# A change to a kernel

A Trainium2 kernel in raw Bass. Each change is traced through the code before it is run; then its result is given, and at the end why.

## The inputs

From the reference program:

~~~python
D_MODEL = 1024
BATCH = 1
SEQ = 512
DEPTH = 2
GRID_W = 64
CTX_LEN = 256
HEAD_DIM = 64
NA_HEADS = 8
NA_WIN_H = 8
NA_WIN_W = 16
GQA_Q_HEADS = 8
GQA_KV_HEADS = 2
GQA_REP = GQA_Q_HEADS // GQA_KV_HEADS
NA_WIDTH = NA_HEADS * HEAD_DIM
GQA_Q_WIDTH = GQA_Q_HEADS * HEAD_DIM
GQA_KV_WIDTH = GQA_KV_HEADS * HEAD_DIM
IN_SIZES = (NA_WIDTH, NA_WIDTH, NA_WIDTH, GQA_Q_WIDTH, GQA_KV_WIDTH, GQA_KV_WIDTH, D_MODEL, D_MODEL)
IN_COLS = sum(IN_SIZES)
IN_SPLITS = tuple(int(v) for v in np.cumsum(IN_SIZES)[:-1])
D_FF = -(-(8 * D_MODEL) // (3 * 256)) * 256
Q_BLOCK = 128
ROPE_THETA = 10000.0
EPS = 1e-6
SCALE = HEAD_DIM ** -0.5
DEPTH_2 = 1
CHUNK = 64
PLE_DIM = 256
D_MIX = D_MODEL
D_CONV = D_MIX // 2
D_LRU = D_MIX - D_CONV
CONV_HEADS = 8
LRU_HEADS = 8
LRU_HEAD_DIM = D_LRU // LRU_HEADS
CONV_WIDTH = 31
LRU_CONV_WIDTH = 4
LRU_C = 8.0
N_GROUPS = 4
EXPERTS_PER_GROUP = 8
N_EXPERTS = N_GROUPS * EXPERTS_PER_GROUP
TOP_K = 2
D_EXPERT = D_MODEL // 2
ROUTE_BLOCK = 128
def setup_inputs(seed=0):
    out = dict(first_inputs(seed))
    for name, value in second_inputs(seed + 1).items():
        if name != "x":
            out[name + "_2"] = value
    return out
def setup_inputs(seed=0):
    import zlib
    import numpy as np
    out = dict(_drawn_inputs(seed))
    spreads = {}
    factors = {'norm1': 4.526,
     'na_rpb': 4.149,
     'q_gain': 8.0,
     'k_gain': 8.0,
     'conv_dw_b_2': 2.967,
     'conv_ln_b_2': 3.854,
     'lru_b_r_2': 8.0,
     'lru_b_i_2': 13.361,
     'b_group_2': 4.986,
     'b_expert_2': 5.378,
     'g_ple_2': 7.754,
     'g_ple_proj_2': 2.884}
    for name, (base, spread) in spreads.items():
        noise = np.random.default_rng([zlib.crc32(name.encode()), seed]).standard_normal(out[name].shape)
        drawn = base * np.exp(spread * noise) if base else spread * noise
        out[name] = __import__('jax').numpy.asarray(drawn.astype(out[name].dtype))
    for name, factor in factors.items():
        out[name] = (out[name] * factor).astype(out[name].dtype)
    return out
~~~

## The kernel

This version passes the check below. Parts that the changes do not touch are left out, as marked.

~~~python
import concourse.bass as bass
from concourse import mybir
from contextlib import ExitStack
import numpy as np
P = 128
D = 1024
KD = D // P
NL, NC = 512, 256
T = NL + NC
LAYERS = 2
FF = 2816
KF = FF // P
HD = 64
GRID = 64
# ... lines 15 to 68 left out
CST = {"ident": 0, "ones": 128, "blk": 256, "rot": 384, "cos": 512, "sin": 1024, "namask": 1536, "iota": 1600,
       "tri": 1664, "one": 1792, "eidx": 1920, "fold": 1956}
NCST = 1956 + 2
def attention_units(l):
    return [(na, t, qb, half) for na in (True, False) for t in range(4)
            for qb in range(6 if l == 0 else 4) for half in range(2)]
TAPS, LTAPS = 31, 4
PE_CONV = (2, 3)
NG4, NE = 4, 32
CAP = 64
PAIRS = NE // 2
NR = NG4 + NE
def build(nc, stream, vecs, consts, xT, ctxT, rpb, experts, router, router_b, lru_w, w_ple, pT, w_gate, out):
    fp32 = mybir.dt.float32
    f32r = mybir.dt.float32r
    ALU = mybir.AluOpType
    ACT = mybir.ActivationFunctionType
    AX = mybir.AxisListType
    ds = bass.ds
    es = ExitStack()
    with es:
        def sb(name, shape):
            return es.enter_context(nc.sbuf_tensor(name, shape, fp32))
        def sem(name):
            return es.enter_context(nc.semaphore(name))
        rows = nc.dram_tensor("bias_rows", (LAYERS * 120, GRID, 128), fp32, kind="Internal").ap()
        rows_in = sem("bias_rows_copied")
        X = sb("X", [P, KD, T])
        def at(name, first, size, dtype=fp32):
            with ExitStack() as place:
                if first:
                    place.enter_context(nc.sbuf_tensor(f"below_{name}", [P, first], fp32))
                return place.enter_context(nc.sbuf_tensor(name, [P, size], dtype))
        B0 = 16384
        ring = at("ring", 0, RING * SLOT).rearrange("p (r n) -> p r n", n=SLOT)
        h_parts = at("h_parts", 4096, 2 * KD * T, f32r)
        B = at("first_block", B0, 26112)
        BR = at("half_slots", B0 + 22016, 4 * D, f32r)
        y_parts = at("y_parts", B0 + 9216, 2 * KD * T, f32r)
        g_parts = at("hidden_parts", B0 + 4608, 2 * KH * T, f32r)
# ... lines 109 to 114 stand in the diff
        total_i = nc.sbuf_tensor("total_i", [P, 1], mybir.dt.int32)
        total_i = es.enter_context(total_i)
        lam8 = sb("lam8", [P, 8, 4])
        vec = sb("vec", [P, NV])
        cst = sb("cst", [P, NCST])
        sc2 = sb("sc2", [P, KD, 32])
        mrow = sb("mod_rows", [P, 256])
        mod = sb("mod", [P, LAYERS * 48, 2])
        amod = sb("amod", [P, LAYERS * 2, KD, 2])
        inv = sb("inverse_sums", [P, 2, P])
        small = sb("small", [P, 4, 8])
        qg8 = sb("qg8", [P, LAYERS])
        epsc = sb("epsc", [P, 1])
        def view(t, at, *shape):
            n = int(np.prod(shape))
            ap = t[:, at:at + n]
            return ap.rearrange("p (a b) -> p a b", b=shape[-1]) if len(shape) == 2 else ap
        HS = [view(h_parts, i * KD * T, KD, T) for i in range(2)]
        SR = [view(BR, i * 2 * D, 2, D) for i in range(2)]
        KNA, Y = view(B, 0, 4, T), view(B, 3072, 8, T)
        QNA, QG = view(B, 3072, 4, T), view(B, 6144, 4, T)
        KG = view(B, 9216, 1, T)
        V = view(B, 9984, 6, 640)
        RAWH, SQH, NGH, CGH = (view(B, 13824 + i * 1536, 2, T) for i in range(4))
        PB = view(B, 13824, 3, T)
        PT = view(B, 13824 + 3 * T, 3, T)
        BIAS = view(B, 13824 + 6 * T, 4, 14 * GRID)
        YS2 = [view(y_parts, i * KD * T, KD, T) for i in range(2)]
        M = Y
        MS2 = YS2
        RAW, SQ, CG = view(B, 0, 2, T), view(B, 1536, 2, T), view(B, 3072, 2, T)
        NG = SQ
        TM = view(B, 4608, 4, T)
        GS = [view(g_parts, i * KH * T, KH, T) for i in range(2)]
        RAW2, NG2, CG2 = view(UW, 19968, 2, T), view(UW, 24576, 2, T), view(UW, 26112, 2, T)
        H = view(h_plain, 0, KD, T)
        ps = [es.enter_context(nc.psum_tensor(f"ps{i}", [P, 1024], fp32)) for i in range(4)]
        ident = cst[:, 0:128]
        onesm = cst[:, CST["ones"]:CST["ones"] + P]
# ... lines 154 to 179 left out
        h_sum = sem("h_even_tiles")
        h_hi, h_lop, h_lov = sem("h_upper"), sem("h_lower_even"), sem("h_lower_odd")
        y_hi, y_lo = sem("y_or_m_upper"), sem("y_or_m_lower")
        gs_hi, gs_lo = sem("hidden_upper"), sem("hidden_lower")
        v_t, v_k = sem("v_turned"), sem("v_kept")
        g_sq = sem("head_squares")
        g_ms = sem("head_mean_square")
        g_rt = sem("head_rooted")
        g_rr = sem("head_rstd")
        g_n = sem("head_normed")
        g_rot = sem("head_rotated")
        g_cos = sem("head_cos")
        g_sin = sem("head_sin")
        g_q = sem("head_roped")
        bias_in = [sem(f"bias_in{i}") for i in range(4)]
        bias_ok = sem("bias_ready")
        s_sc, s_m1, s_m2 = sem("scores_done"), sem("window_max"), sem("context_max")
        s_mx = sem("max_ready")
        s_exp, s_tr, s_pta, s_ptb = sem("exp_done"), sem("turned"), sem("turned_kept_a"), sem("turned_kept_b")
        s_pv, s_ri, s_dg, s_y = sem("pv_done"), sem("rowsum_inverse"), sem("inverse_diagonal"), sem("y_kept")
        mod_kept, mod_turned, sc_zero = sem("mod_rows_kept"), sem("mod_turned"), sem("c_zeroed")
        merged = sem("merged_ready")
        mod_sum = sem("mod_summed")
        small_q = sem("query_gain_ready")
        small_ok = sem("small_ready")
        xo = sem("x_out")
        UC = view(UW, 0, 4, TAPS - 1 + NL)
        XL = view(UW, 2176, 4, LTAPS - 1 + NL)
        GL = view(UW, 4240, 4, NL)
        CV = view(UW, 6288, 4, NL)
        XR = view(UW, 8336, 4, NL)
        LA = view(UW, 10384, 4, NL)
        LU = view(UW, 12432, 4, NL)
        LH = view(UW, 14480, 4, NL)
        TH = view(UW, 16528, 4, NL)
        WB = UW[:, 23040:24064].rearrange("p (g t n) -> p g t n", g=2, t=4)
        DG = UW[:, 21504:23040].rearrange("p (i n) -> p i n", n=P)
        NDG = 12
        MR = UW[:, 0:12 * SLOT].rearrange("p (q n) -> p q n", n=SLOT)
# ... lines 219 to 225 stand in the diff
        EB = view(UW, 8192, KD, NL)
# ... lines 227 to 232 stand in the diff
            if c < 3:
                at = 19968 + 4608 + c * D + k * P
                return UW[:, at:at + P]
            return H[:, k // 2, NL + (k % 2) * P:NL + (k % 2 + 1) * P]
        def htok_half(c, q):
            if c < 3:
                at = 19968 + 4608 + c * D + q * 4 * P
                return UW[:, at:at + 4 * P].rearrange("p (a b) -> p a b", a=2)
            return H[:, 2 * q:2 * q + 2, NL:NL + 2 * P]
        zeroed = sem("pads_zeroed")
        wb_in, wb_zero = sem("lru_weights_in"), sem("lru_weights_zeroed")
        chain = sem("vector_chain")
        lam_e, lam_a = sem("lambda_exp"), sem("lambda_abs")
        h2 = sem("plain_h_ready")
        conv_t = sem("conv_taps")
        conv_p, conv_k = sem("conv_products"), sem("conv_kept")
        diag, lconv = sem("diagonals"), sem("short_conv_ready")
        gpe, gact = sem("lru_gate_products"), sem("lru_gates_ready")
        lth, lexp, lm2, lsq = sem("lru_tanh"), sem("lru_decay"), sem("lru_square"), sem("lru_root")
        ylru, lnm, lnc, lns = sem("lru_branch_ready"), sem("ln_mean"), sem("ln_centred"), sem("ln_squares")
        lnv, lnr, lnn, yconv = sem("ln_variance"), sem("ln_rooted"), sem("ln_normed"), sem("conv_branch_ready")
        r_in, rl, re1, re2 = sem("router_in"), sem("route_logits"), sem("route_exp_in"), sem("route_exp")
        r_mask, r_pos, r_ok = sem("route_mask"), sem("route_positions"), sem("route_ready")
# ... lines 256 to 262 stand in the diff
        m_sc, m_add = sem("scattered"), sem("added_to_x")
        p_in, e_pe, e_k, e_sq, e_ms = sem("ple_in"), sem("e_products"), sem("e_kept"), sem("e_squares"), sem("e_mean")
        e_rt, e_ok = sem("e_rooted"), sem("e_ready")
        pg_pe, pg_a, pg_in = sem("ple_gate_product"), sem("ple_gate"), sem("ple_gate_loaded")
        m_eq, m_dec, r_lam = sem("places_found"), sem("places_lowered"), sem("lambda_ready")
        def rtile(at, a, b):
            return scr[:, at:at + a * b].rearrange("p (a b) -> p a b", b=b)
        rexp = [scr[:, 848:864], scr[:, 904:908]]
        block = es.enter_context(nc.Block())
        def pieces(nt):
            return [(a, min(a + 512, nt)) for a in range(0, nt, 512)]
        NGS = {n: NG if n < 5 else NG2 for n in range(9)}
        CGS = {n: CG if n < 5 else CG2 for n in range(9)}
        U0 = [0, len(attention_units(0))]
        def updating_step(n, m):
            if n % 2:
                return 2 * SLOT0[n // 2, "w_o"] + m
            return 2 * SLOT0[n // 2 - 1, "ffn_out1"] + 4 * (m // 2) + 2 + m % 2
        def raw_half(s):
            n = s // 2
            w = ring[:, n % RING, 0:CHUNKS[n] * 256].rearrange("p (k n) -> p k n", n=256)
            return w[:, :, (s % 2) * P:(s % 2 + 1) * P]
        def part(x, s):
            return SR[x][:, s % 2, 0:CHUNKS[s // 2] * P].rearrange("p (k n) -> p k n", n=P)
        def ev(who, s, per=0, i=0):
            if isinstance(i, int):
                return evacuated(who, s + per * i)
            return (evacuated(who, s + per) - evacuated(who, s)) * i + evacuated(who, s)
        @block.sync
        def _(sp):
            def load(n, i=0):
                m = n - RING
                if m >= 0 and SPLIT[2 * m]:
                    sp.wait_ge(lo_done, 8 * i + splits(2 * m + 1))
                elif m >= 0:
                    sp.wait_ge(steps, 8 * i + (2 * m + 2))
                k = CHUNKS[n]
                sp.dma_start(ring[:, n % RING, 0:k * 256],
                             stream[ds(4 * i + n, 1), :, 0:k * 256].rearrange("a p n -> p (a n)"))\
                  .then_inc(loaded[n % RING], 16)
            def load_phase(n0, count):
# ... lines 304 to 306 left out
                if rounds > 0:
                    with sp.Fori(1, 1 + rounds) as i:
# ... lines 309 to 330 left out
            sp.dma_start(scr[:, 5120:7168], w_ple).then_inc(p_in, 16)
            sp.dma_start(scr[:, 7168:8192], pT).then_inc(p_in, 16)
            sp.wait_ge(r_ok, 1)
            total = sp.value_load(total_i[0:1, 0:1], min_val=PAIRS, max_val=PAIRS * (NL // CAP))
            with sp.Fori(1, total) as i:
                j = i % PAIRS
                for q in range(12):
                    sp.wait_ge(m_steps, 12 * i + (q // 2 * 2 - 10))
                    sp.dma_start(MR[:, q, :], experts[ds(j, 1), q].rearrange("a p n -> p (a n)")).then_inc(m_load[q], 16)
            sp.wait_ge(m_steps, 12 * total)
# ... lines 341 to 347 left out
        def _(pe):
# ... lines 349 to 403 left out
            for l in range(LAYERS):
# ... lines 405 to 421 left out
                def turn_v(j, s):
# ... lines 423 to 428 left out
                    for c in range(6):
                        last = nc.tensor.transpose(ps[2][:, c * P:(c + 1) * P], RAWH[:, (j + 1) % 2, c * P:(c + 1) * P],
                                                   ident)
# ... lines 432 to 524 left out
                with pe.Fori(1, 4) as i:
# ... lines 526 to 531 left out
                for hf in range(2):
# ... lines 533 to 538 left out
                    with pe.Fori(0, (KH - 3) // 2) as i:
# ... lines 540 to 550 left out
                    with pe.Fori(1, 4) as i:
# ... lines 552 to 600 left out
                    wait_half(s)
                w = ring[:, (s // 2) % RING, :].rearrange("p (k n) -> p k n", n=256)
                for n, k in enumerate((4, 5, 6, 7, 0, 1, 2, 3)):
                    if j == 0 and k < 4:
                        pe.wait_ge(yconv, k + 1)
                    rhs = CV[:, k, :] if k < 4 else LH[:, k - 4, :]
                    last = nc.tensor.matmul(ps[s % 2][:, 0:NL], w[:, k, (s % 2) * P:(s % 2 + 1) * P], rhs,
                                            start=n == 0, stop=n == KD - 1)
                last.then_inc(steps, 1)
            spread_sum(6, NL)
            pe.wait_ge(r_in, 32)
            pe.wait_ge(lnr, 1)
            pe.wait_ge(h2, 16)
            for c in range(4):
                for k in range(KD):
                    last = nc.tensor.matmul(ps[3][:, c * 64:c * 64 + NR], H[:, k, c * P:(c + 1) * P], WR[:, k, :],
                                            start=k == 0, stop=k == KD - 1)
            last.then_inc(rl, 1)
            pe.wait_ge(rooted, 7)
            for c in range(3):
                if c < 2:
                    wait_half(2 * N_STREAM + c)
                for k in range(KD):
                    last = nc.tensor.transpose(ps[c][:, k * P:(k + 1) * P], H[:, k, c * P:(c + 1) * P], ident)
                last.then_inc(ht, 1)
            pe.wait_ge(htk_a, 1)
            pe.wait_ge(htk_v, 1)
            for k in range(KD):
                last = nc.tensor.transpose(ps[0][:, k * P:(k + 1) * P], H[:, k, 3 * P:4 * P], ident)
            last.then_inc(ht, 1)
            pe.wait_ge(r_mask, 1)
            for c in range(4):
                for b in range(c + 1):
                    nc.tensor.matmul(ps[3][:, c * 32:(c + 1) * 32], tri if b == c else ones1, SEL[:, b * 32:(b + 1) * 32],
                                     start=b == 0, stop=b == c)
            for b in range(4):
                last = nc.tensor.matmul(ps[3][:, 128:160], ones1, SEL[:, b * 32:(b + 1) * 32], start=b == 0, stop=b == 3)
            last.then_inc(r_pos, 1)
            pe.wait_ge(htk_a, 4)
# ... lines 640 to 656 stand in the diff
                    for kk in range(2):
                        q = 4 * w13 + 2 * kk
                        pe.wait_ge(m_load[q], 16 * i + 16)
                        pe.wait_ge(m_load[q + 1], 16 * i + 16)
                        for k in range(4):
                            for x in range(2):
                                w = MR[:, q + x, k * 512:(k + 1) * 512]
                                last = nc.tensor.matmul(ps[1][CAP * x:CAP * x + CAP, 512 * w13:512 * w13 + 512],
# ... lines 665 to 670 stand in the diff
                last.then_inc(m_gt, 1)
                pe.wait_ge(m_gk, i + 1)
                for kk in range(2):
                    q = 8 + 2 * kk
                    pe.wait_ge(m_load[q], 16 * i + 16)
                    pe.wait_ge(m_load[q + 1], 16 * i + 16)
                    for k in range(2):
                        for n in range(2):
                            for x in range(2):
                                w = MR[:, q + x, k * D + 512 * n:k * D + 512 * n + 512]
                                last = nc.tensor.matmul(ps[2][CAP * x:CAP * x + CAP, 512 * n:512 * n + 512],
# ... lines 682 to 694 stand in the diff
                if m >= 2:
                    pe.wait_ge(e_sq, m - 1)
                for k in range(2):
                    last = nc.tensor.matmul(ps[m % 2][:, 0:NL], WP[:, k, m * P:(m + 1) * P], PTT[:, k, :],
                                            start=k == 0, stop=k == 1)
                last.then_inc(e_pe, 1)
            spread_sum(7, NL)
            for m in range(KD):
                pe.wait_ge(e_sq, m + 1)
                last = nc.tensor.matmul(ps[3][:, 0:NL], onesm, EQ[:, m, :], start=m == 0, stop=m == KD - 1)
            last.then_inc(e_ms, 1)
            for m in range(KD):
                if m % 2 == 0:
                    pe.wait_ge(pg_in, 64)
                if m >= 2:
                    pe.wait_ge(pg_a, m - 1)
                w = MR[:, m // 2, :].rearrange("p (k n) -> p k n", n=256)
                for k in range(KD):
                    if m == 0:
                        pe.wait_ge(h2, 17 + k)
                    last = nc.tensor.matmul(ps[m % 2][:, 0:NL], w[:, k, (m % 2) * P:(m % 2 + 1) * P], H[:, k, 0:NL],
                                            start=k == 0, stop=k == KD - 1)
                last.then_inc(pg_pe, 1)
            spread_sum(8, NL)
        @block.scalar
        def _(act):
            act.dma_start(vec[:, :], vecs).then_inc(inputs, 16)
            act.dma_start(cst[:, :], consts).then_inc(inputs, 16)
            for k in range(KD):
                act.dma_start(X[:, k, 0:NL], xT[k * P:(k + 1) * P, :]).then_inc(x_loaded, 16)
                act.dma_start(X[:, k, NL:T], ctxT[k * P:(k + 1) * P, :]).then_inc(x_loaded, 16)
            act.wait_ge(inputs, 32)
            act.wait_ge(sc_zero, 1)
            act.activation(sc2[:, :, 0:2], vcol("c2", 0, 16).rearrange("p (k n) -> p k n", n=2), ACT.Silu)\
               .then_inc(silu_done, 1)
            def keep_mod(n):
                act.wait_ge(steps, 2 * n + 2)
                act.activation(mrow[:, :], ps[3][:, 512:768], ACT.Copy).then_inc(mod_kept, 1)
            def squares(n, nt, tiles=range(KD)):
# ... lines 734 to 748 left out
            def upper_h(l, which, nt):
                n = 2 * l + which
                for k in range(KD):
# ... lines 752 to 758 left out
                    if k % 2 == 0:
                        last.then_inc(h_sum, 1)
                        act.wait_ge(h_sum, 4 * n + k // 2 + 1)
                        last = act.activation(HS[0][:, k, 0:nt], TM[:, k % 4, 0:nt], ACT.Copy)
                    last.then_inc(h_hi, 1)
            def upper(s, per=0, i=0):
# ... lines 765 to 768 left out
                act.activation(part(0, s), raw_half(s), ACT.Copy).then_inc(hi_done, 1)
            act.wait_ge(small_ok, 1)
            squares(0, T)
            for l in range(LAYERS):
# ... lines 773 to 781 left out
                def keep_head(t):
# ... lines 783 to 788 left out
                    act.activation(RAWH[:, t % 2, 0:nt], ps[s % 2][:, 0:nt], ACT.Copy).then_inc(evac["A"], 1)
# ... lines 790 to 796 left out
                def keep_v_features(j, s):
# ... lines 798 to 804 left out
                    act.activation(RAWH[:, (j + 1) % 2, 0:T], ps[s % 2][:, 0:T], ACT.Copy).then_inc(evac["A"], 1)
                def keep_v(j):
                    at = 512 if j == 0 else (j - 1) * P
                    act.wait_ge(v_t, 5 * l + j + 1)
                    act.activation(V[:, :, at:at + P], ps[2][:, 0:T].rearrange("p (c n) -> p c n", n=P), ACT.Copy)\
# ... lines 810 to 817 left out
                for j in range(4):
                    step_done(s + j)
                    act.activation(KNA[:, j, :], ps[(s + j) % 2][:, 0:T], ACT.Copy).then_inc(evac["A"], 1)
# ... lines 821 to 823 left out
                for j in range(4):
                    step_done(s + j)
                    act.activation(QNA[:, j, 0:ntq], ps[(s + j) % 2][:, 0:ntq], ACT.Copy, scale=QSCALE)\
# ... lines 827 to 839 left out
                for i in range(NU + 4):
                    if 2 <= i < NU + 2:
# ... lines 842 to 844 left out
                        if units[i - 2][2] < 4:
                            act.wait_ge(s_tr, 2 * u + 1)
                            act.activation(PT[:, u % 3, 0:512], ps[2][:, 0:512], ACT.Copy).then_inc(s_pta, 1)
                        else:
                            act.wait_ge(s_tr, 2 * u + 2)
                            act.activation(small[:, 3, 7:8], epsc[:, 0:1], ACT.Copy).then_inc(s_pta, 1)
                    if i < NU:
# ... lines 852 to 856 left out
                        act.activation(PB[:, u % 3, c0:T], ps[i % 2][:, c0:T], ACT.Exp, bias=small[:, 0, u % 8:u % 8 + 1],
                                       accum_out=small[:, 1, u % 8:u % 8 + 1]).then_inc(s_exp, 1)
# ... lines 859 to 861 left out
                    if i >= 4 and i % 2 == 0:
# ... lines 863 to 865 left out
                        act.activation(Y[:, (0 if na else 4) + t, qb * P:(qb + 1) * P],
                                       ps[3][:, P * (w % 2):P * (w % 2) + P], ACT.Copy).then_inc(s_y, 1)
# ... lines 868 to 872 left out
                for k in range(KD):
                    act.activation(YS2[0][:, k, 0:nt], Y[:, k, 0:nt], ACT.Copy).then_inc(y_hi, 1)
# ... lines 875 to 888 left out
                with act.Fori(1, 4) as i:
                    gates(i)
                act.wait_ge(steps, 2 * SLOT0[l, "w_o"])
                for k in range(KD):
                    act.wait_ge(merged, 8 * l + k + 1)
                    act.activation(MS2[0][:, k, 0:nt], M[:, k, 0:nt], ACT.Copy).then_inc(y_hi, 1)
# ... lines 895 to 899 left out
                for hf in range(2):
                    s0 = 2 * SLOT0[l, f"ffn_in{hf}"]
                    done = (2 * l + hf) * KH
                    def hidden(j0, j1, i=0):
                        for j in range(j0, j1):
# ... lines 905 to 916 left out
                            act.activation(dst, src, ACT.Copy).then_inc(gs_hi, 1)
                    hidden(0, 3)
                    with act.Fori(0, (KH - 3) // 2) as i:
# ... lines 920 to 941 left out
            for t in range(4):
                s = s0 + 8 + t
                act.wait_ge(steps, s + 1)
                act.activation(XL[:, t, LTAPS - 1:LTAPS - 1 + NL], ps[s % 2][:, 0:NL], ACT.Copy).then_inc(evac["A"], 1)
            for t in range(4):
                s = s0 + 12 + t
                act.wait_ge(steps, s + 1)
                act.activation(GL[:, t, :], ps[s % 2][:, 0:NL], ACT.Gelu_apprx_tanh).then_inc(evac["A"], 1)
            for j in range(8):
                t, g = j // 2, j % 2
                act.wait_ge(gpe, j + 1)
                act.activation((LA, LU)[g][:, t, :], ps[2 + (j % 4) // 2][:, 512 * (j % 2):512 * (j % 2) + 512],
                               ACT.Sigmoid, bias=vcol(("b_r", "b_i")[g], t)).then_inc(gact, 1)
            act.wait_ge(r_lam, 1)
            for t in range(4):
                act.wait_ge(gact, 2 * t + 1)
                act.activation(TH[:, t, :], LA[:, t, :], ACT.Tanh, scale=lam8[:, 6, t:t + 1]).then_inc(lth, 1)
            for t in range(4):
                act.wait_ge(lth, t + 1)
                act.activation(LA[:, t, :], LA[:, t, :], ACT.Exp, scale=lam8[:, 7, t:t + 1]).then_inc(lexp, 1)
            for n, t in enumerate(PE_CONV):
                act.wait_ge(conv_p, TAPS * (n + 1))
                act.activation(CV[:, t, :], ps[n][:, 0:NL], ACT.Identity, bias=vcol("conv_b", t)).then_inc(conv_k, 1)
            for t in range(4):
                act.wait_ge(lm2, t + 1)
                act.activation(TH[:, t, :], TH[:, t, :], ACT.Sqrt).then_inc(lsq, 1)
            for t in range(4):
                act.wait_ge(lnc, t + 1)
                act.wait_ge(ylru, t + 1)
                act.activation(TH[:, t, :], CV[:, t, :], ACT.Square).then_inc(lns, 1)
            act.wait_ge(lnv, 1)
            act.activation(RAW2[:, 0, 0:NL], ps[3][:, 0:NL], ACT.Sqrt, bias=epsc[:, 0:1], scale=2.0).then_inc(lnr, 1)
            for t in range(4):
                act.wait_ge(lnn, t + 1)
                act.activation(CV[:, t, :], CV[:, t, :], ACT.Silu, scale=vcol("ln_g", t), bias=vcol("ln_b", t))\
                   .then_inc(yconv, 1)
            squares(6, NL)
            root(6, NL)
            for c in range(4):
                if c == 3:
                    for n in range(2):
                        act.wait_ge(re1, n + 1)
                        act.activation(rexp[n], rexp[n], ACT.Exp).then_inc(re2, 1)
                act.wait_ge(ht, c + 1)
                act.activation(htok_half(c, 0), ps[c % 3][:, 0:512].rearrange("p (a b) -> p a b", a=2), ACT.Copy)\
# ... lines 987 to 1003 stand in the diff
                act.wait_ge(e_pe, m + 1)
                act.activation(EB[:, m, :], ps[m % 2][:, 0:NL], ACT.Copy).then_inc(e_k, 1)
                act.activation(EQ[:, m, :], ps[m % 2][:, 0:NL], ACT.Square).then_inc(e_sq, 1)
            root(7, NL)
            act.wait_ge(e_ms, 1)
            act.activation(RE, ps[3][:, 0:NL], ACT.Sqrt, bias=epsc[:, 0:1]).then_inc(e_rt, 1)
            for m in range(KD):
                act.wait_ge(pg_pe, m + 1)
                if m >= 2:
                    act.wait_ge(x_upd, 8 + m - 1)
                act.activation(PG[:, m % 2, :], ps[m % 2][:, 0:NL], ACT.Sigmoid).then_inc(pg_a, 1)
            squares(8, NL)
            root(8, NL)
        @block.gpsimd
        def _(pool):
            def sum_squares(n, nt, tiles=range(KD)):
                total, sq = NGS[n], CGS[n]
                for m in tiles:
                    pool.wait_ge(squared, 8 * n + m + 1)
                    if m == 0:
                        nc.gpsimd.tensor_copy(total[:, 0, 0:nt], sq[:, 0, 0:nt]).then_inc(summed, 1)
                    else:
                        pool.wait_ge(summed, 8 * n + m)
                        nc.gpsimd.tensor_tensor(total[:, 0, 0:nt], total[:, 0, 0:nt], sq[:, m % 2, 0:nt], ALU.add)\
                            .then_inc(summed, 1)
            def lower(s, per=0, i=0):
                if not is_split(s):
                    return
                pool.wait_ge(hi_done, per * i + splits(s))
                nc.gpsimd.tensor_tensor(part(1, s), raw_half(s), part(0, s).bitcast(fp32), ALU.subtract)\
                    .then_inc(lo_done, 1)
            def lower_h(n, nt):
                for k in range(0, KD, 2):
                    pool.wait_ge(h_hi, 8 * n + k + 1)
                    nc.gpsimd.tensor_tensor(HS[1][:, k, 0:nt], TM[:, k % 4, 0:nt], HS[0][:, k, 0:nt].bitcast(fp32),
                                            ALU.subtract).then_inc(h_lop, 1)
            nc.gpsimd.memset(sc2[:, :, :], 0.0).then_inc(sc_zero, 1)
            nc.gpsimd.memset(epsc[:, :], EPS).then_inc(small_ok, 1)
            sum_squares(0, T)
# ... lines 1043 to 1063 left out
            for l in range(LAYERS):
# ... lines 1065 to 1094 left out
                with pool.Fori(0, 4) as i:
# ... lines 1096 to 1101 left out
                for hf in range(2):
                    s0 = 2 * SLOT0[l, f"ffn_in{hf}"]
                    with pool.Fori(0, KH // 2) as i:
# ... lines 1105 to 1129 left out
            for c in range(TAPS * len(PE_CONV)):
# ... lines 1131 to 1133 left out
                nc.gpsimd.tensor_scalar(DG[:, c % NDG, :], ident, vcol("conv_w", 4 * d + t), None, ALU.mult)\
# ... lines 1135 to 1138 left out
        def _(dve):
# ... lines 1140 to 1143 left out
            def times_rstd(n, nt):
# ... lines 1145 to 1149 left out
                def lower_h(k):
                    dve.wait_ge(h_hi, 8 * n + k + 1)
                    for kind, a, b in kinds():
                        last = nc.vector.scalar_tensor_tensor(out=HS[1][:, k, a:b], in0=TM[:, k % 4, a:b],
                                                              scalar=mod[:, 48 * l + 24 * which + k, kind:kind + 1],
                                                              in1=HS[0][:, k, a:b].bitcast(fp32), op0=ALU.add,
                                                              op1=ALU.subtract)
# ... lines 1157 to 1192 left out
            for l in range(LAYERS):
# ... lines 1194 to 1225 left out
                for i in range(NU + 4):
                    if i < NU:
# ... lines 1228 to 1231 left out
                        if na and qb < 4:
                            h = 2 * t + half
                            dve.wait_ge(bias_ok, 8 * l + h + 1)
                            at = (6 - 2 * qb) * GRID
                            nc.vector.tensor_tensor(ps[i % 2][:, 0:512], ps[i % 2][:, 0:512],
                                                    BIAS[:, h % 4, at:at + 512], ALU.add).then_inc(s_m1, 1)
# ... lines 1238 to 1241 left out
                    if 1 <= i < NU + 1:
# ... lines 1243 to 1249 left out
                        nc.vector.tensor_scalar(inv[:, u % 2, :], ident, small[:, 2, c:c + 1], None, ALU.mult)\
# ... lines 1251 to 1265 left out
                def lower_y(parts, src, first):
                    for k in range(KD):
                        dve.wait_ge(y_hi, first + k + 1)
                        nc.vector.tensor_tensor(parts[1][:, k, 0:nt], src[:, k, 0:nt], parts[0][:, k, 0:nt].bitcast(fp32),
                                                ALU.subtract).then_inc(y_lo, 1)
# ... lines 1271 to 1288 left out
                with dve.Fori(1, 4) as i:
# ... lines 1290 to 1303 left out
                for hf in range(2):
                    s0 = 2 * SLOT0[l, f"ffn_in{hf}"]
                    done = (2 * l + hf) * KH
                    def hidden(j0, j1, i=0):
                        for j in range(j0, j1):
# ... lines 1309 to 1319 left out
                            nc.vector.tensor_tensor(dst, g, hi.bitcast(fp32), ALU.subtract).then_inc(gs_lo, 1)
                    hidden(0, 3)
                    with dve.Fori(0, (KH - 3) // 2) as i:
# ... lines 1323 to 1425 left out
            col4 = [scr[:, 880 + 4 * i:884 + 4 * i] for i in range(8)]
            gmax, gbest, gsum, m1, b1, m2, dif, den = col4
            def hottest(hot, vals, eq, cand, top, best, n):
# ... lines 1429 to 1431 left out
                link(nc.vector.scalar_tensor_tensor(out=cand, in0=eq, scalar=100.0, in1=idx, op0=ALU.mult,
                                                    op1=ALU.subtract))
# ... lines 1434 to 1441 left out
            nc.vector.tensor_tensor(GSH, g4, over(gmax, NG4), ALU.subtract).then_inc(re1, 1)
# ... lines 1443 to 1448 left out
            hottest(OH2, EM, EQU, CAND, m2, b1, NE)
            mask = r3(SEL[:, 0:128], NE)
            nc.vector.tensor_tensor(mask, OH1, OH2, ALU.add).then_inc(r_mask, 1)
            nc.vector.tensor_tensor(dif, m2, m1, ALU.subtract).then_inc(re1, 1)
            for c in range(4):
                dve.wait_ge(ht, c + 1)
                nc.vector.tensor_copy(htok_half(c, 1), ps[c % 3][:, 512:1024].rearrange("p (a b) -> p a b", a=2))\
                    .then_inc(htk_v, 1)
            dve.wait_ge(re2, 2)
            link(nc.vector.tensor_reduce(gsum, GSH, AX.X, ALU.add))
            link(nc.vector.tensor_scalar(den, dif, 1.0, None, ALU.add))
            link(nc.vector.tensor_tensor(gsum, gsum, den, ALU.mult))
            link(nc.vector.reciprocal(m1, gsum))
            link(nc.vector.tensor_tensor(m2, m1, dif, ALU.mult))
            link(nc.vector.tensor_tensor(OH1, OH1, over(m1, NE), ALU.mult))
            link(nc.vector.tensor_tensor(OH2, OH2, over(m2, NE), ALU.mult))
            link(nc.vector.tensor_tensor(gate[:, :, :], OH1, OH2, ALU.add))
            dve.wait_ge(r_pos, 1)
            link(nc.vector.scalar_tensor_tensor(out=pos[:, :, :], in0=r3(ps[3][:, 0:128], NE), scalar=1.0, in1=mask,
                                                op0=ALU.add, op1=ALU.mult))
            link(nc.vector.tensor_scalar(pos[:, :, :], pos[:, :, :], -1.0, None, ALU.add))
            cnt = scr[:, 912:944]
            link(nc.vector.tensor_copy(cnt, ps[3][:, 128:160]))
            link(nc.vector.tensor_reduce(gmax[:, 0:1], cnt, AX.X, ALU.max))
            passes = scr[:, 944:952]
            link(nc.vector.tensor_scalar(passes, cst[:, CST["iota"]:CST["iota"] + 8], float(CAP), None, ALU.mult))
            link(nc.vector.tensor_tensor(passes, passes, gmax[:, 0:1].to_broadcast([P, 8]), ALU.is_lt))
            link(nc.vector.tensor_reduce(gmax[:, 1:2], passes, AX.X, ALU.add))
            link(nc.vector.tensor_scalar(gmax[:, 2:3], gmax[:, 1:2], float(PAIRS), None, ALU.mult))
            nc.vector.tensor_copy(total_i[:, :], gmax[:, 2:3]).then_inc(r_ok, 1)
            dve.wait_ge(r_ok, 1)
            total = dve.value_load(total_i[0:1, 0:1], min_val=PAIRS, max_val=PAIRS * (NL // CAP))
            iota = cst[:, CST["iota"]:CST["iota"] + CAP]
            sel4 = SEL.rearrange("p (c x n) -> p c x n", c=4, x=2)
            selg4 = SELG.rearrange("p (c x n) -> p c x n", c=4, x=2)
            shape4 = [P, 4, 2, CAP]
            def select(j, first=False):
                two = pos[:, :, ds(2 * j, 2)] if not first else pos[:, :, 0:2]
                wts = gate[:, :, ds(2 * j, 2)] if not first else gate[:, :, 0:2]
# ... lines 1488 to 1514 stand in the diff
            link(nc.vector.reciprocal(RE, RE))
            dve.wait_ge(e_k, 8)
            for m in range(KD):
                nc.vector.scalar_tensor_tensor(out=EB[:, m, :], in0=EB[:, m, :], scalar=vcol("g_proj", m), in1=RE,
                                               op0=ALU.mult, op1=ALU.mult).then_inc(e_ok, 1)
            for m in range(KD):
                dve.wait_ge(pg_a, m + 1)
                dve.wait_ge(e_ok, m + 1)
                link(nc.vector.tensor_tensor(PG[:, m % 2, :], PG[:, m % 2, :], EB[:, m, :], ALU.mult))
                nc.vector.tensor_tensor(X[:, m, 0:NL], X[:, m, 0:NL], PG[:, m % 2, :], ALU.add).then_inc(x_upd, 1)
            rstd(8, NL)
            for k in range(KD):
                nc.vector.scalar_tensor_tensor(out=X[:, k, 0:NL], in0=X[:, k, 0:NL], scalar=vcol("g_final", k),
                                               in1=NGS[8][:, 1, 0:NL], op0=ALU.mult, op1=ALU.mult).then_inc(x_upd, 1)
def slots(w):
    k, n = w.shape
    return w.reshape(k // P, P, n // 256, 256).transpose(2, 1, 0, 3).reshape(n // 256, P, -1)
def lay_out(x):
    f = np.float32
    z = np.zeros((N_STREAM, P, SLOT), f)
    def put(l, name, blocks):
        n = SLOT0[l, name]
        for b in blocks:
            z[n:n + b.shape[0], :, :b.shape[2]] = b
            n += b.shape[0]
    for l in range(LAYERS):
        wm, w = x["w_mod"][l], x["w_in"][l]
        if l == 0:
            put(0, "mod_head", [slots(wm[:, :2048])])
            put(0, "mod_rest", [slots(wm[:, 2048:]), slots(x["w_mod"][1][:, :2048])])
        else:
            put(1, "mod_rest", [slots(wm[:, 2048:])])
        naq, nak, nav, gq, gk, gv, ga, gb = np.split(w, np.cumsum([512, 512, 512, 512, 128, 128, 1024]), axis=1)
        order = [h for t in range(4) for h in (t, t + 4)]
        gq = gq.reshape(D, 8, HD)[:, order].reshape(D, 512)
        put(l, "gq", [slots(gq)])
        put(l, "gkv", [slots(np.concatenate([gk, gv], axis=1))])
        put(l, "nak", [slots(nak)])
# ... lines 1553 to 1585 left out
    def chunks(w, rows, per):
        w = w.reshape(PAIRS, 2, rows // P // per, per, P, -1).transpose(0, 2, 1, 4, 3, 5)
        return w.reshape(PAIRS, -1, P, SLOT)
# ... lines 1589 to 1639 left out
~~~

## The check

Each version is built for the chip and then run in the instruction-level simulator with its race detector on. The run must end, and the outputs must be finite and agree with the reference within bounds. A version can fail by a data race, a semaphore race, a deadlock, NaN or inf, wrong values, a read of memory that it has not written, or a refusal by the build. The simulator fills memory that was never written with NaN and refuses most reads of bytes that still belong to an earlier tile. The race detector takes semaphore waits and drains, with what follows from them, as order. Queue order serves between TensorE's matmuls and transposes, except in the row-tile case below; on another engine it does not order a compute instruction's write after an earlier compute instruction's read, whatever the distance. It also counts as data races, when nothing orders them, two engines on one PSUM bank and 32-partition quadrant, reads included; two matmuls from different row tiles of one tiling mode into one bank and quadrant; and two Pool instructions in which different Q7 cores both read or both write the same 16 partitions, the cores being counted from each operand's start partition. A wait on an engine's compute instruction covers its earlier compute instructions. Most reads of SBUF or PSUM bytes last written under another tensor's name are refused, padding included.

## Change 1, to the kernel above

~~~diff
--- before.py
+++ after.py
@@ -109,6 +109,7 @@
         scr = at("scratch", 0, 8192)
         h_plain = at("h_plain", 8192, KD * T)
         UW = at("second_block", 14336, 28160)
+        m_parts = at("expert_parts", 8192, KD * T, f32r)
         es.enter_context(nc.sbuf_tensor("common_memory", [P, 42496], fp32))
         gate = sb("gate", [P, 4, NE])
         pos = sb("pos", [P, 4, NE])
@@ -219,7 +220,9 @@
         XG = view(scr, 0, KD, 2 * CAP)
         SEL, SELG, SELT, GH = (scr[:, 1024 + 512 * i:1536 + 512 * i] for i in range(4))
         GT = view(scr, 3072, 4, 2 * CAP)
-        YS = scr[:, 4096:5120]
+        mp = m_parts.rearrange("p (a b) -> p a b", b=T)
+        PICK = mp[:, 0, 0:NL]
+        YP = [mp[:, 2 + 2 * i:4 + 2 * i, 0:NL] for i in range(2)]
         WP = view(scr, 5120, 2, D)
         PTT = view(scr, 7168, 2, NL)
         SGM = UW[:, 27648:28160]
@@ -227,6 +230,7 @@
         EQ = view(UW, 14336, KD, NL)
         PG = view(UW, 12288, 2, NL)
         RE = UW[:, 13312:13824]
+        wslot = sb("wslot", [P, 1])
         WR = sb("wr", [P, KD, NR])
         rb = sb("rb", [P, NR])
         def htok(c, k):
@@ -256,7 +260,8 @@
         ht, htk_a, htk_v = sem("tokens_turned"), sem("tokens_kept_a"), sem("tokens_kept_v")
         m_load = [sem(f"expert_slot{q}_loaded") for q in range(12)]
         m_steps = sem("expert_slots_used")
-        m_sel, m_selt, m_seltk = sem("selection_ready"), sem("selection_turned"), sem("selection_kept")
+        m_sel, m_selt = sem("selection_ready"), sem("selection_turned")
+        m_w, m_pick = sem("slot_weights_ready"), sem("picks_ready")
         m_xg, m_xga, m_xgv = sem("tokens_gathered"), sem("gathered_kept_a"), sem("gathered_kept_v")
         m_act, m_g, m_gt, m_gk = sem("expert_silu"), sem("expert_hidden"), sem("hidden_turned"), sem("hidden_kept")
         m_ysa, m_ysv = sem("expert_out_kept_a"), sem("expert_out_kept_v")
@@ -640,17 +645,20 @@
             pe.wait_ge(htk_v, 4)
             pe.wait_ge(r_ok, 1)
             total = pe.value_load(total_i[0:1, 0:1], min_val=PAIRS, max_val=PAIRS * (NL // CAP))
-            with pe.Fori(0, total) as i:
-                pe.wait_ge(m_sel, i + 1)
-                for c in range(4):
-                    last = nc.tensor.transpose(ps[3][:, c * P:(c + 1) * P], SELG[:, c * P:(c + 1) * P], ident)
-                last.then_inc(m_selt, 1)
-                pe.wait_ge(m_add, 8 * i + 1)
+            def gather():
                 for k in range(KD):
                     for c in range(4):
                         last = nc.tensor.matmul(ps[0][:, k * P:(k + 1) * P], htok(c, k), SEL[:, c * P:(c + 1) * P],
                                                 start=c == 0, stop=c == 3)
                 last.then_inc(m_xg, 1)
+            def turn_selection():
+                for c in range(4):
+                    last = nc.tensor.transpose(ps[3][:, c * P:(c + 1) * P], SELG[:, c * P:(c + 1) * P], ident)
+                last.then_inc(m_selt, 1)
+            pe.wait_ge(m_sel, 1)
+            gather()
+            turn_selection()
+            with pe.Fori(0, total) as i:
                 pe.wait_ge(m_xga, i + 1)
                 pe.wait_ge(m_xgv, i + 1)
                 for w13 in range(2):
@@ -665,6 +673,9 @@
                                                         XG[:, 4 * kk + k, x * CAP:(x + 1) * CAP], w,
                                                         start=kk == 0 and k == 0, stop=kk == 1 and k == 3)
                         last.then_inc(m_steps, 2)
+                pe.wait_ge(m_sel, i + 2)
+                pe.wait_ge(m_add, 8 * i + 1)
+                gather()
                 pe.wait_ge(m_g, i + 1)
                 for k in range(4):
                     last = nc.tensor.transpose(ps[3][:, 512 + k * P:640 + k * P], GH[:, k * P:(k + 1) * P], ident)
@@ -682,13 +693,19 @@
                                                         GT[:, 2 * kk + k, x * CAP:(x + 1) * CAP], w,
                                                         start=kk == 0 and k == 0, stop=kk == 1 and k == 1)
                     last.then_inc(m_steps, 2)
-                pe.wait_ge(m_seltk, i + 1)
+                pe.wait_ge(m_w, i + 1)
+                pe.wait_ge(m_pick, i + 1)
+                turn_selection()
+                pe.wait_ge(m_xga, i + 2)
+                pe.wait_ge(m_xgv, i + 2)
+                pe.wait_ge(m_ysv, i + 1)
                 for m in range(KD):
-                    pe.wait_ge((m_ysa, m_ysv)[m // 4], i + 1)
                     if m >= 2:
                         pe.wait_ge(m_add, 8 * i + m)
-                    nc.tensor.matmul(ps[0][:, 512 * (m % 2):512 * (m % 2) + 512], YS[:, m * P:(m + 1) * P], SELT,
-                                     start=True, stop=True).then_inc(m_sc, 1)
+                    for x in range(2):
+                        last = nc.tensor.matmul(ps[0][:, 512 * (m % 2):512 * (m % 2) + 512],
+                                                YP[x][:, m // 4, (m % 4) * P:(m % 4 + 1) * P], PICK, start=x == 0, stop=x == 1)
+                    last.then_inc(m_sc, 1)
             pe.wait_ge(p_in, 32)
             pe.wait_ge(m_add, 8 * total + 1)
             for m in range(KD):
@@ -987,17 +1004,26 @@
                    .then_inc(htk_a, 1)
             act.wait_ge(r_ok, 1)
             total = act.value_load(total_i[0:1, 0:1], min_val=PAIRS, max_val=PAIRS * (NL // CAP))
+            def gathered(n):
+                act.wait_ge(m_xg, n)
+                act.activation(scr[:, 0:512], ps[0][:, 0:512], ACT.Copy).then_inc(m_xga, 1)
+            def slot_weights(n):
+                act.wait_ge(m_selt, n)
+                act.activation(SELT, ps[3][:, 0:512], ACT.Copy, accum_out=wslot[:, 0:1]).then_inc(m_w, 1)
+            gathered(1)
+            slot_weights(1)
             with act.Fori(0, total) as i:
-                act.wait_ge(m_selt, i + 1)
-                act.activation(SELT, ps[3][:, 0:512], ACT.Copy).then_inc(m_seltk, 1)
-                act.wait_ge(m_xg, i + 1)
-                act.activation(scr[:, 0:512], ps[0][:, 0:512], ACT.Copy).then_inc(m_xga, 1)
                 act.wait_ge(m_steps, 12 * i + 4)
                 act.activation(SGM, ps[1][:, 0:512], ACT.Silu).then_inc(m_act, 1)
+                gathered(i + 2)
                 act.wait_ge(m_gt, i + 1)
                 act.activation(scr[:, 3072:3584], ps[3][:, 512:1024], ACT.Copy).then_inc(m_gk, 1)
+                act.wait_ge(m_w, i + 1)
                 act.wait_ge(m_steps, 12 * i + 12)
-                act.activation(YS[:, 0:512], ps[2][:, 0:512], ACT.Copy).then_inc(m_ysa, 1)
+                act.activation(YP[0], ps[2][:, :].rearrange("p (a b) -> p a b", a=2), ACT.Copy, scale=wslot[:, 0:1])\
+                   .then_inc(m_ysa, 1)
+                act.wait_ge(m_ysv, i + 1)
+                slot_weights(i + 2)
             act.wait_ge(m_add, 8 * total + 1)
             squares(7, NL)
             for m in range(KD):
@@ -1488,27 +1514,40 @@
                 nc.vector.tensor_tensor(sel4, iota[:, None, None, :].to_broadcast(shape4),
                                         two[:, :, :, None].to_broadcast(shape4), ALU.is_equal).then_inc(m_eq, 1)
                 return two, wts
+            def picks(n):
+                dve.wait_ge(m_w, n)
+                nc.vector.tensor_scalar(PICK, SELT, 0.0, None, ALU.is_gt).then_inc(m_pick, 1)
+            def gathered(n):
+                dve.wait_ge(m_xg, n)
+                nc.vector.tensor_copy(scr[:, 512:1024], ps[0][:, 512:1024]).then_inc(m_xgv, 1)
             two, wts = select(0, True)
             dve.wait_ge(m_eq, 1)
             nc.vector.tensor_tensor(selg4, sel4, wts[:, :, :, None].to_broadcast(shape4), ALU.mult).then_inc(m_sel, 1)
             nc.vector.tensor_scalar(two, two, -float(CAP), None, ALU.add).then_inc(m_add, 1)
-            with dve.Fori(0, total) as i:
-                dve.wait_ge(m_xg, i + 1)
-                nc.vector.tensor_copy(scr[:, 512:1024], ps[0][:, 512:1024]).then_inc(m_xgv, 1)
-                dve.wait_ge(m_selt, i + 1)
-                two, wts = select((i + 1) % PAIRS)
-                dve.wait_ge(m_eq, i + 2)
+            def select_next(n):
+                dve.wait_ge(m_selt, n)
+                two, wts = select(n % PAIRS)
+                dve.wait_ge(m_eq, n + 1)
                 nc.vector.tensor_tensor(selg4, sel4, wts[:, :, :, None].to_broadcast(shape4), ALU.mult).then_inc(m_sel, 1)
                 nc.vector.tensor_scalar(two, two, -float(CAP), None, ALU.add).then_inc(m_dec, 1)
+            gathered(1)
+            picks(1)
+            select_next(1)
+            with dve.Fori(0, total) as i:
                 dve.wait_ge(m_act, i + 1)
                 dve.wait_ge(m_steps, 12 * i + 8)
                 nc.vector.tensor_tensor(GH, ps[1][:, 512:1024], SGM, ALU.mult).then_inc(m_g, 1)
-                dve.wait_ge(m_steps, 12 * i + 12)
-                nc.vector.tensor_copy(YS[:, 512:1024], ps[2][:, 512:1024]).then_inc(m_ysv, 1)
+                gathered(i + 2)
+                dve.wait_ge(m_ysa, i + 1)
+                nc.vector.scalar_tensor_tensor(out=YP[1], in0=ps[2][:, :].rearrange("p (a b) -> p a b", a=2),
+                                               scalar=wslot[:, 0:1], in1=YP[0].bitcast(fp32), op0=ALU.mult,
+                                               op1=ALU.subtract).then_inc(m_ysv, 1)
                 for m in range(KD):
                     dve.wait_ge(m_sc, 8 * i + (m + 1))
                     nc.vector.tensor_tensor(X[:, m, 0:NL], ps[0][:, 512 * (m % 2):512 * (m % 2) + 512], X[:, m, 0:NL],
                                             ALU.add).then_inc(m_add, 1)
+                picks(i + 2)
+                select_next(i + 2)
             dve.wait_ge(m_add, 8 * total + 1)
             plain_norm(7, "g_ple")
             dve.wait_ge(e_rt, 1)
~~~

### Trace

1. Hunks in order.
 - Adds `m_parts`, f32r, at offset 8192, 6144 words, over `h_plain`.
 - Drops `YS`; adds `PICK` (row 0 of `mp`, columns 0:512) and `YP[0]`, `YP[1]` (rows 2-3 and 4-5, columns 0:512).
 - Adds `wslot` [P,1].
 - Semaphores: `m_seltk` out, `m_w` and `m_pick` in.
 - PE: gather and turn go before the loop for trip 0, then inside it for the next trip; the scatter is now two f32r matmuls per m.
 - ACT: `gathered`, `slot_weights` with `accum_out`, `YP[0]` scaled.
 - DVE: `picks`, `gathered`, `select_next`, and `YP[1]` as a residue.

2. Addresses. `m_parts` covers 8192..14336, the bytes of `h_plain` (8192 + 8·768). Row r starts at 8192+768r. `PICK` is 8192..8704, `YP[0]` is rows 2-3 with columns 0:512, `YP[1]` rows 4-5. `H[:, k, 0:NL]` shares columns 0:512 of these rows; `htok(3, k)` uses `H[:, k//2, NL+...]`, columns 512:768 of rows 0-3. So token chunk 3 stays untouched. The H columns 0:512 are read by the router and by the four `ht` transposes, all before `m_sel`'s gather on PE.

3. Who overwrites H first, and is it ordered? `picks(1)` waits `m_w` 1, which ACT increments after `m_selt` 1, which PE increments after all `ht` transposes. Ordered. `YP[0]` waits `m_steps`, later still. Afterwards `plain_norm(7, "g_ple")` must rewrite H; PE waits `h2` 17+k before `pg`. Its last `PICK`/`YP` readers are the scatter matmuls, and DVE's `m_add` waits on `m_sc` cover them. H is read under `h_plain` only after that rewrite. `htok(3, k)` reads bytes last written as `h_plain`, columns 512:768, which `m_parts` never writes.

4. Tensor names. `PICK` and `YP` are written and read only as `m_parts`; `YP[0].bitcast(fp32)` is the same tensor, as with `HS[0]...bitcast(fp32)`. Each `YP[x][:, m//4, (m%4)*P:...]` lies in 0:512. Written fully: shape [P,2,512] from `ps[2][:, :]` viewed (2,512). Fits.

5. Matmul dtypes. lhsT `YP` f32r and rhs `PICK` f32r, both f32r, K=128, M=128, N=512: one bank. `PICK` is 0/1, exact. `YP[0]` is rounded by the ACT write, `YP[1]` = ps·w − YP[0], rounded. The sum is close to fp32. Good.

6. Weights. `SELG` transposed has slot rows (x, slot) by token columns: chunk c gives `ps[3][:, c*128...]`, so row s holds the gate weight of its single token. `accum_out` sums the row, giving the one weight. `PICK` = `SELT` > 0. Gates are products of softmax-like positive values, so >0 except under underflow; then the contribution is nil as well. Empty slot: row zero, `wslot` 0, `PICK` 0. Does `accum_out` accumulate onto an earlier value? Lines `accum_out=small[:, 1, ...]` reuse eight columns over many units in the attention as fresh sums, and nothing printed zeroes those columns between uses. The Trainium skill (ScalarE tables) says the accumulator output adds the results along the free dim. So fresh per instruction.

7. PE and counters, trip i=0. Before the loop: `m_sel`≥1, gather 1 (`m_xg`=1), turn 1 (`m_selt`=1). ACT: `gathered(1)`, `slot_weights(1)`. DVE: `select(0)` gives `m_eq` 1, `m_sel` 1, `m_add` 1; `gathered(1)`, `picks(1)`, `select_next(1)`: waits `m_selt` 1, writes `SEL`, `SELG`, `m_eq` 2, `m_sel` 2, `m_dec` 1. `m_selt` comes after gather 1 on PE, so the overwrite of `SEL` is ordered.
 The PE loop: waits `m_xga` 1, `m_xgv` 1; w13 matmuls; `m_steps` 4 then 8. Then `m_sel` 2, `m_add` 1 pass; gather 2. DVE waits `m_act` 1, `m_steps` 8, writes `GH`, `m_g` 1, `gathered(2)`. ACT: `SGM`, `gathered(2)`, `m_gt`, `GT`. PE: `m_g` 1, turn GH, `m_gt` 1, waits `m_gk` 1, down matmuls to `m_steps` 12, then `m_w` 1, `m_pick` 1, `turn_selection` 2, `m_xga` 2, `m_xgv` 2, `m_ysv` 1. ACT writes `YP[0]` after 12; DVE `YP[1]` after `m_ysa` 1. Scatter. DVE adds to X, `m_add` 2..9, then `picks(2)`, `select_next(2)`. No cycle shows.

8. Is `XG` (`scr` 0:1024) overwritten while w13 matmuls read it? `gathered(i+2)` waits `m_xg` i+2, after those matmuls on PE. Ordered. `GT` and `GH`: `GH` of trip 1 is written after `m_steps` 20, past turn GH of trip 0.

9. PSUM banks. `ps[0]` spans banks 0-1. Gather 2 writes `ps[0]` after `m_add` 1; at i=1 after `m_add` 9, so X adds of trip 0 are done. Scatter m=0 waits `m_xga`, `m_xgv`. Scatter m waits `m_add` 8i+m, i.e. add m−2 done (1+8i+m−1). Good.
 ACT reads bank 0 columns 0:512 and DVE bank 1, different banks. `ps[2]`: ACT reads both banks for `YP[0]`, then DVE after `m_ysa`. Next down matmuls come after `m_gk` 2, and PE has already passed `m_ysv` 1. Fine.
 `ps[3]`: turn_selection 2 writes 0:512 (one bank). ACT reads it in `slot_weights(2)`. Its previous read: `m_w` 1, waited. Turn GH writes bank 512:1024, ACT's read of it precedes `m_gk`. The first turn in `ps[3]` 0:512: DVE reads `ps[3]` for `pos`, `cnt` before `r_ok`, which PE waited. `ps[1]`: w13=0 of trip 1 overwrites bank 0 after `SGM` read: `m_g` 1 follows `m_act` 1. Good.

10. `SELT` and `wslot`, ACT/DVE. `slot_weights(2)` rewrites `SELT`; its reader is `picks(1)` on DVE, and ACT waits `m_ysv` 1 and `m_selt` 2, which follows `m_pick` 1. `wslot` readers: `YP[0]` on ACT (waited through `m_ysv`, which follows `m_ysa`) and `YP[1]` (`m_ysv`). DVE reads `wslot` with order from `m_ysa`, ACT having waited `m_w`. `picks(2)` writes `PICK` over the scatter's read: DVE waited `m_sc` 8. `YP[0]` of trip 1 against scatter of trip 0: ACT waits `m_steps` 24, on PE after it. `YP[1]` waits `m_ysa` 2. ordered.

11. `SELG` and `SEL` at trip ends. `select_next(2)` waits `m_selt` 2, after gather 2. `select(n)` reads `pos` lowered by the previous `two` write; within DVE, is that write ordered with the next read? `m_dec` was incremented but its waits sit in left-out lines 1488 on or so of `select`. With `n % PAIRS` rising, pos columns 2j recur 16 trips later. The shown `two` write uses pair (i+1)%16, same counts of `m_dec` as before: before, select 1 + i, `m_dec` i at trip i; now `select_next(n)` has `m_dec` n−1 done. Even unseen, later DVE waits on the same engine's semaphore (`m_pick`? none) or round trips: `m_sel` n+1 follows `two`? No, `two` is issued after the `m_sel` increment; but DVE's own `dve.wait_ge(m_eq, n+1)` of the following trip waits on a later DVE instruction and so covers it.

12. The last trip, i=total−1. PE waits `m_sel` total+1: from `select_next(total)`, issued at trip total−2. Gather total+1 and turn total+1 run; ACT `gathered(total+1)`, `slot_weights(total+1)`; DVE `picks(total+1)`, `select_next(total+1)` with `m_selt` total+1. All are produced. `n % PAIRS` with n=i+2 a register expression, as `(i+1) % PAIRS` was. The extra selections lower `pos` twice past the end, harmless.

13. After the loop. PE waits `m_add` 8·total+1 and writes `ps[0]` 0:512 (m=0 of `e_pe`); the readers were X adds. `select_next(total+1)` still writes `SEL`, `SELG` at `scr` 1024:2048, `PICK` reads `SELT`; `EB` and `EQ` lie in `UW`, RE likewise. ACT `squares(7)` uses `CG2`, at `UW` 26112, and is not those bytes. `plain_norm` rewrites H over `PICK` (written by DVE `picks(total+1)`, on `m_pick`): WAW on DVE, same engine. Does the detector need a wait? DVE's `m_selt`/`m_eq` wait in `select_next(total+1)` follows `picks`, and `m_eq` covers earlier DVE instructions. Ordered.
 ACT's `gathered(total+1)` read of `ps[0]` precedes PE's scatter by `m_xga`. `slot_weights(total+1)` reads `ps[3]` bank 0; PE's `e_ms` matmuls write `ps[3]` after waits on `e_sq`, which ACT increments on later instructions, so `e_sq` covers it.

14. `p_in`: WP at `scr` 5120:7168 and PTT at 7168:8192, untouched. `scr` 4096:5120 is now unused. EB at `UW` 8192: KD·512 = 4096, to 12288, above MR's 12·SLOT region if SLOT is 2048 (24576)? EB overlaps MR in `UW` and is written after the loop; the loads for `pg` are in left-out lines and this change moves neither.

15. Operand legality. `PICK` tensor_scalar: SBUF to SBUF f32r. `scalar_tensor_tensor`: one PSUM input, one SBUF, pointer scalar SBUF, all at quadrant 0. ACT `scale=wslot[:, 0:1]` is a pointer scale. Matmul f32r with both operands written as f32r. Space: only `wslot`, 4 bytes per partition (padded), plus a `m_parts` overlay inside 42496 words; semaphores net +1. The total cannot be formed.

16. Semaphore waits. `m_steps` keeps 12 per trip; the sync wait is unchanged. MR slot refill: `m_steps` ≥ 12i+(...) same. Each new semaphore has one incrementing engine: `m_w` ACT, `m_pick` DVE.

17. Same-engine order on ACT: `slot_weights` writes `wslot`, then `YP[0]` reads it after `act.wait_ge(m_w, i + 1)`. DVE: `picks` reads `SELT` after `m_w`.

18. Weighing. The riskiest new access is `PICK`/`YP` over live `H` columns; it closes by `pe`'s queue before `m_selt` and by the `m_w` wait, with `htok` chunk 3 kept in columns 512:768. Second is `scr` 0:512 rewritten a trip early, closed by `m_xg` i+2. No fault survives; the residual risk lies in left-out lines and the semaphore count. The forecast is a pass.

Verdict before the run: it passes the check (chance of passing: 77 in 100).

### Result

The version passed the check.

## Why change 1 passed

A near version failed with a data race:

~~~text
PsumBankConflict: PSUM bank conflict (core 0): Activation READ(ps3) and the earlier DVE READ(ps3) both use PSUM bank 6, partitions 0-31, and nothing orders them: the earlier instruction is DVE instruction #1318 and engine Activation is only synchronized with DVE instructions through #1315.
[cut]
~~~

From that version to this one:

~~~diff
--- before.py
+++ after.py
@@ -1516,6 +1516,6 @@
                 return two, wts
             def picks(n):
-                dve.wait_ge(m_selt, n)
-                nc.vector.tensor_scalar(PICK, ps[3][:, 0:512], 0.0, None, ALU.is_gt).then_inc(m_pick, 1)
+                dve.wait_ge(m_w, n)
+                nc.vector.tensor_scalar(PICK, SELT, 0.0, None, ALU.is_gt).then_inc(m_pick, 1)
             def gathered(n):
                 dve.wait_ge(m_xg, n)
~~~

The easiest place to break was the lower bank of `ps[3]`, where `turn_selection` leaves the turned selection. Both ACT (copy and row sum) and DVE (the 0/1 `PICK`) need it.

In the near version `picks` waited `m_selt` and read `ps[3][:, 0:512]`. ACT's `slot_weights` also waits only `m_selt` before its own read of that bank, so nothing ordered the two reads. The message reports this: Activation READ and earlier DVE READ of `ps3`, bank 6, with ACT synchronized only through #1315 while the DVE read is #1318. The message as printed names no source line; #1318 is `picks`, the one DVE read of that bank that the repair takes away, since DVE's earlier printed reads of `ps[3]` come before `r_ok`, which ACT has waited for.

In this version `dve.wait_ge(m_w, n)` comes first and `nc.vector.tensor_scalar(PICK, SELT, ...)` reads the SBUF copy. DVE thus leaves that bank alone in the loop, and `m_w` orders the copy before its reader. PE's `pe.wait_ge(m_w, i + 1)` holds back the next turn until ACT has read the bank. `pe.wait_ge(m_pick, i + 1)`, through the next `m_selt`, keeps ACT from rewriting `SELT` before DVE has read it.

The deciding rule, that two engines on one bank and quadrant conflict even when both read, is in the check, the message and the Trainium skill's PSUM page. That page also measures the collision as a real error on trn2. The near version on a chip: not run.

The trace in hindsight. The forecast was right. Steps 10 and 17 decided it, with "`picks` reads `SELT` after `m_w`". Step 9 treated ACT's read of `ps[3]` but never said that DVE does not read that bank in the loop, and step 18 ranked `H` first.

False words:
- Step 9, "overwrites bank 0": the lower half of `ps[1]` is bank 2, as `ps3` starting at bank 6 confirms. Step 13 has the same slip: its "`ps[3]` bank 0" is bank 6.
- Step 11, "its waits sit in left-out lines 1488 on": those lines stand in the diff, and no printed line waits on `m_dec`. The later `m_eq` wait covers the write. The step's pair "(i+1)%16" is the old loop's; the new loop calls `select_next(i + 2)`, so its pair is (i+2)%16.
- Step 14, "above MR's", put as a question: with 2048-word slots `MR` ends at 24576, so `EB` at 8192 to 12288 lies inside it, as the step's next sentence says.

Step 6 guessed at the accumulator's reset. The pass settles that for the simulator only.

To carry over. When a change gives a second engine a use for data in a PSUM bank, check that no two engines read that bank and quadrant off the same semaphore. Look for a wait on the first reader's own increment, or for a read of its SBUF copy instead.
